# A change to a kernel

A Trainium2 kernel in raw Bass. Each change is traced through the code before it is run; then its result is given, and at the end why.

## The inputs

From the reference program:

~~~python
D_MODEL = 1024
BATCH = 1
SEQ = 256
DEPTH = 4
N_MIXERS = 3
HEAD_DIM = 64
N_HEADS = 12
MIX_WIDTH = N_HEADS * HEAD_DIM
N_MEM = 256
N_MEM_HEADS = 4
MEM_WIDTH = N_MEM_HEADS * HEAD_DIM
ROPE_DIM = HEAD_DIM // 4
ROPE_THETA = 500000.0
POS_OFFSET_RANGE = 8192
IDX_HEADS = 8
IDX_DIM = 64
TOPK_MAX = 256
QBLOCK_A = 64
DIL_PAIRS = ((128, 1), (512, 4), (2048, 16))
B_GROUP_HEADS = 4
B_V_DIM = MIX_WIDTH // B_GROUP_HEADS
MOBA_BLOCK = 256
MOBA_TOPK = 3
QBLOCK_C = 16
D_FF = -(-8 * D_MODEL // (3 * 256)) * 256
ALPHA = (2 * DEPTH) ** 0.25
BETA = (8 * DEPTH) ** -0.25
LN_EPS = 1e-5
WIDTH_A = 3 * MIX_WIDTH + IDX_HEADS * IDX_DIM + IDX_HEADS + IDX_DIM + MEM_WIDTH
WIDTH_BC = 3 * MIX_WIDTH + MEM_WIDTH
DEPTH_2 = 2
CHUNK = 64
D_MIX = D_MODEL
D_RET = D_MIX // 2
D_SB = D_MIX - D_RET
RET_HEADS = 4
RET_HEAD_DIM = D_RET // RET_HEADS
SB_HEADS = 8
SB_HEAD_DIM = D_SB // SB_HEADS
Q_BLOCK = 128
ROPE_BASE = 10000.0
EPS = 1e-6
ADA_SCALE = 0.2
D_IN = sum(SPLIT_SIZES)
def setup_inputs(seed=0):
    out = dict(first_inputs(seed))
    for name, value in second_inputs(seed + 1).items():
        if name != "x":
            out[name + "_2"] = value
    return out
def setup_inputs(seed=0):
    import zlib
    import numpy as np
    out = dict(_drawn_inputs(seed))
    spreads = {}
    factors = {'mem_ln_g': 8.0,
     'mem_ln_b': 8.0,
     'idx_kn_g': 8.0,
     'idx_kn_b': 8.0,
     'norm_g_2': 8.0,
     'b_ada_2': 3.584,
     'final_g_2': 2.796}
    for name, (base, spread) in spreads.items():
        noise = np.random.default_rng([zlib.crc32(name.encode()), seed]).standard_normal(out[name].shape)
        drawn = base * np.exp(spread * noise) if base else spread * noise
        out[name] = __import__('jax').numpy.asarray(drawn.astype(out[name].dtype))
    for name, factor in factors.items():
        out[name] = (out[name] * factor).astype(out[name].dtype)
    return out
~~~

## The kernel

This version passes the check below. Parts that the changes do not touch are left out, as marked.

~~~python
from collections import namedtuple
from contextlib import ExitStack
import numpy as np
import concourse.bass as bass
from concourse import mybir
F32 = mybir.dt.float32
F32R = mybir.dt.float32r
BF16 = mybir.dt.bfloat16
I32 = mybir.dt.int32
ALU = mybir.AluOpType
ACT = mybir.ActivationFunctionType
AX = mybir.AxisListType
P = 128
D = 1024
SEQ = 256
RB = SEQ // P
KC = D // P
KINDS = "ABCA"
LAST = len(KINDS) - 1
HD = 64
NH = 12
MIX = NH * HD
MEM_H = 4
MEMW = MEM_H * HD
IDX_H = 8
# ... lines 26 to 28 left out
TOPK = min(256, SEQ // 4)
# ... lines 30 to 32 left out
D_FF = 2816
FF_STEP = 256
FF_STEPS = D_FF // FF_STEP
ALPHA = float((2 * len(KINDS)) ** 0.25)
LN_EPS = 1e-5
DEPTH_2 = 2
CHUNK = 64
RET_H, RET_D = 4, 128
SB_H, SB_D = 8, 64
EPS_2 = 1e-6
ROPE_BASE = 10000.0
TW = 2048
BLK = 512
# ... lines 46 to 57 left out
    def hit(self, key=None, by=1):
        self.count += by
        if key is not None:
            self.value[key] = self.count
        return self.sem
    def at(self, key):
        return self.sem, self.value.get(key, -1)
    def now(self):
        return self.sem, self.count
class Ring:
    def __init__(self, sems, places):
        self.sems, self.places, self.uses = sems, places, 0
    def take(self):
        self.uses += 1
        return self.uses - 1
# ... lines 73 to 78 left out
    def out(self, use):
        return self.sem(use), use // len(self.places) + 1
# ... lines 81 to 83 left out
    def wait_ge(self, sem, value):
        assert value >= 0
        if self.seen.get(sem.num, 0) < value:
            self.e.wait_ge(sem, value)
            self.seen[sem.num] = value
# ... lines 89 to 95 left out
    def wait_ge(self, sem, value):
        pass
# ... lines 98 to 103 left out
Dots = namedtuple("Dots", "layer rb heads wide prob")
# ... lines 105 to 110 left out
class Plan:
    def __init__(self, gemm, wide, tr):
        self.gemms, self.wide, self.tr = gemm, wide, tr
        self.steps, self.tiles, self.ending = [], [], []
# ... lines 115 to 120 stand in the diff
        self.rets, self.sticks = {}, {}
        self.make()
    def add(self, what, job=None):
        self.steps.append((what, job))
# ... lines 125 to 127 left out
    def low(self):
        for _ in range(self.rounded):
            self.add("low")
        self.rounded = 0
    def split(self):
        self.low()
        if self.owed:
            self.owed -= 1
            self.high()
        self.owed, self.given_back = self.owed + self.given_back, 0
    def tile(self, *what):
        self.tiles.append(Tile(*what))
        return len(self.tiles) - 1
    def xt(self, gen, rb, groups=(0, 1)):
        if gen not in self.gens and gen[0] != "mem":
            self.before[gen] = self.gens[-1] if self.gens else None
            self.gens.append(gen)
        for g in groups:
            use = self.xt_uses[gen, rb, g] = self.tr.take()
            after = self.units[gen[1], rb][-1 if g else (2 if KINDS[gen[1]] == "B" else 1)] if gen[0] == "mix" else None
            self.add("xt", Xt(gen, rb, g, use, after))
    def gemm(self, t, rb, half, gen, ring, use, kind="block", prompt=False, part=None):
# ... lines 150 to 154 left out
        self.last[t] = rb
# ... lines 156 to 164 left out
    def beside(self, *generators):
        self.background[:] = [self.abreast(*self.background, *generators)]
    def drain(self):
        while self.background:
            self.step_background()
    def on(self):
        self.step_background()
        self.split()
    def ahead(self):
# ... lines 174 to 180 stand in the diff
            for rb in range(RB):
                if t == rb == 0:
                    self.gemm(t, rb, half, gen, "gemm", uses[rb], part=0)
                    self.xt(gen, 1)
                self.gemm(t, rb, half, gen, "gemm", uses[rb], part=1 if t == rb == 0 else None)
                if half:
# ... lines 187 to 193 stand in the diff
            t = self.tile(name, layer, cols, "half", 4 * half)
# ... lines 195 to 199 left out
    def group(self, blocks, gen, after, prompt=False, more=None):
# ... lines 201 to 204 left out
        for rb in range(RB):
# ... lines 206 to 220 left out
        for rb in range(RB):
# ... lines 222 to 224 left out
    def evacuate(self, where, silu=False, by=("act", "dve")):
        def then(rb, use, tile, ring="gemm"):
# ... lines 227 to 229 left out
        return then
# ... lines 231 to 236 stand in the diff
        while waiting or middle or oldest:
# ... lines 238 to 258 left out
    def take_prob(self, user):
        self.prob_user.append(user)
        return len(self.prob_user) - 1
    def memory_norm(self):
        for rb in range(RB):
# ... lines 264 to 272 left out
        for pair in PAIRS:
# ... lines 274 to 288 left out
    def memory_rows(self, g):
        def then():
# ... lines 291 to 294 left out
    def ada_tile(self):
        layer, c, half = self.ada_left.pop(0)
        t = self.tile("w_ada_2", layer, c * BLK, "half", 4 * half)
        row = 6 * layer + c
        if half:
            self.ada_tiles[row] = t
            self.add("ada_halves", row)
            self.ada_waiting.append(row)
    def ada_row(self):
        for row in self.ada_waiting:
# ... lines 305 to 310 stand in the diff
        for rb in range(RB):
            self.add("rope", ("qi", layer, rb))
        yield
        for rb in range(RB):
            self.add("ki_norm", (layer, rb))
        yield
        for rb in range(RB):
            self.turn("qi", layer, rb, range(4), "act")
        yield
        for rb in range(RB):
# ... lines 321 to 336 stand in the diff
            yield
        self.turn(what, layer, rb, range(0, 4), "act")
        self.turn(what, layer, rb, range(4, 6), "act" if KINDS[layer] == "A" else "dve")
    def turn_both(self, layer, what):
        for rb in range(RB):
# ... lines 342 to 358 left out
    def own_units(self, layer, rb):
        if KINDS[layer] == "B":
            return [self.unit(layer, rb, "dil", (h,)) for h in range(DIL_H)]
        per = 4 if rb else 6
# ... lines 363 to 372 left out
    def feed_forward(self, layer):
        gen, out = ("ff", layer), ("ln2", layer)
        acc = [self.wide.take() for _ in range(RB)]
        def gate(step):
            def then(rb, use, tile):
# ... lines 378 to 380 left out
        def turn(step):
            self.ff_turn[layer, step] = self.tr.take()
            self.add("turn_h", (layer, step))
        def down(step, t, rb, prompt=False, part=None):
# ... lines 385 to 415 left out
        for rb in range(RB):
# ... lines 417 to 458 left out
    def first_layer(self, layer):
        kind, gen, a, mix = KINDS[layer], ("in", layer), KINDS[:layer].count("A"), ("mix", layer)
        w_in = {"A": "w_in_a", "B": "w_in_b", "C": "w_in_c"}[kind]
        at = a if kind == "A" else 0
        def late():
# ... lines 464 to 467 left out
        def proj(c):
            by = ("act", "act" if kind == "A" and c < 3 else "dve")
            return w_in, at, ("proj", c), "half", self.evacuate(("proj", layer, c), by=by)
        def project(c):
            self.block(*proj(c)[:3], gen, proj(c)[-1])
        qi = (w_in, at, 3 * MIX, "half", self.evacuate(("qi", layer)))
        def queries(rb):
            def then():
# ... lines 476 to 481 left out
        def beside(hooks):
            uses = [self.gemms.take() for _ in range(RB)]
            for half in range(2):
                t = self.tile(w_in, at, None, "beside", 4 * half)
                for rb in range(RB):
                    self.gemm(t, rb, half, gen, "gemm", uses[rb], "beside")
                    if half:
                        beside_out(rb, uses[rb], t)
                    hooks[half][rb]()
        def first_columns(more):
            halves = [self.tile(w_in, at, 3 * MIX, "half", 4 * half) for half in range(2)]
            t = [self.tile(w_in, at, None, "beside", 4 * half) for half in range(2)]
            t_more = self.tile(*more[:4], 0)
            uses_more = []
            for rb in range(RB):
                use, use_ki = self.gemms.take(), self.gemms.take()
                uses_more.append(self.wide.take())
                for half in range(2):
# ... lines 500 to 522 stand in the diff
            self.drain()
            beside([[self.on, self.on], [self.memory_rows(0), self.on]])
# ... lines 525 to 534 left out
        self.out_and_forward(layer)
    def attention(self, layer, gen, keys, values, tail):
# ... lines 537 to 544 stand in the diff
            self.beside(units)
            self.step_background()
        def keys_turned(rb):
            def then():
                self.beside(self.turn_heads(layer, "k", rb, 2 if kind == "A" and rb == 0 else 1))
                self.step_background() if late else self.on()
            return then
# ... lines 552 to 561 stand in the diff
                self.gemm(tiles[half], n, half, gen, "gemm", use, sort)
                if half:
# ... lines 564 to 575 stand in the diff
        def first_turned():
            if kind == "A":
# ... lines 578 to 581 left out
        def turned():
            if kind == "B":
# ... lines 584 to 596 stand in the diff
        mix = ("mix", layer)
        key = ("ln1", layer)
        def sums(h):
            def then(rb, use, tile):
# ... lines 601 to 606 left out
        late = []
        def units_on():
# ... lines 609 to 614 stand in the diff
            self.xt(mix, 1, (0,))
# ... lines 616 to 624 stand in the diff
                self.add("load_kv", layer + 1)
        def rows_turned():
# ... lines 627 to 671 left out
    def stick_work(self, layer):
        units = [self.stick_breaking(layer, n) for n in range(SB_H // 2)]
# ... lines 674 to 677 left out
    def headed(self, units, steps):
        if steps:
            next(units[0])
            units[0] = self.begun(units[0])
        for _ in range(steps):
            yield
        yield from self.pipelined(units)
# ... lines 685 to 688 left out
    def second_layer(self, layer):
        gen, mix = ("sin", layer), ("sout", layer)
        def proj(c):
            return "w_in_2", layer, c * BLK, "half", self.evacuate(("proj2", layer, c), c % 4 == 3, ("act", "act" if c % 4 == 3 else "dve"))
        def project(c):
            self.block(*proj(c)[:3], gen, proj(c)[-1])
# ... lines 695 to 719 left out
        self.beside(self.pipelined([self.retention(layer, h) for h in range(RET_H)]))
        for c, what in ((4, "sq"), (5, "sk")):
# ... lines 722 to 728 left out
        def gate(rb):
            def then():
                self.on()
                if rb == 0:
                    self.drain()
# ... lines 734 to 742 left out
        self.drain()
        def sums(h):
            def then(rb, use, tile):
                late.append(Gated(layer, rb, h, tile, "gemm", use))
            return then
# ... lines 748 to 754 stand in the diff
        def first():
            self.split()
# ... lines 757 to 765 left out
        def third():
            if layer + 1 < DEPTH_2:
                self.xt(("sin", layer + 1), 0, (1,))
# ... lines 769 to 777 stand in the diff
    def make(self):
        self.load_norm("mem")
# ... lines 780 to 785 left out
        for layer in range(len(KINDS)):
# ... lines 787 to 793 stand in the diff
        self.place = {t: g for g, t in enumerate(self.places)}
        steps, highs, lows, done = [], iter(self.places), iter(self.places), 0
        for what, job in self.steps:
# ... lines 797 to 824 left out
    for i, (n, left, right, cols) in enumerate(work):
# ... lines 826 to 831 left out
    plan = K.plan
    if where[:2] == ("proj", 0) and where[2] > 1:
        for layer in range(1, len(KINDS)):
# ... lines 835 to 838 left out
        part, layer = where[2], where[1]
# ... lines 840 to 848 left out
def tensor_program(pe, K):
    e, plan, psum = pe.e, K.plan, K.psum
    def xt(j):
        stage, rb, g = j.gen[0], j.rb, j.g
        pe.wait_ge(*K.tr.free(j.use))
        if j.gen == ("in", 0):
            pe.wait_ge(*K.ld_ident.at(0))
            pe.wait_ge(*K.ld_x[rb].at(0))
            src = K.x[:, rb, :]
        elif stage in ("in", "ff"):
            pe.wait_ge(*K.biased.at((("ln1", j.gen[1]) if stage == "ff" else ("ln2", j.gen[1] - 1), rb, g)))
            src = K.x[:, rb, :]
        elif stage == "mem":
            pe.wait_ge(*K.biased.at(("mem", rb, g)))
            src = K.mem_rows[:, rb, :]
        elif stage == "mix":
            pe.wait_ge(*K.tr.out(j.after.out))
            src = K.mixed[:, rb, :]
        elif stage == "sin":
            pe.wait_ge(*K.modulated.at((j.gen[1], rb, g)))
            src = K.rows2[:, rb, :]
        else:
            pe.wait_ge(*(K.sb_gated.at((j.gen[1], rb)) if g else K.ret_gated.at((j.gen[1], rb))))
            src = K.rows2[:, rb, :]
        for c in range(4):
            m = e.transpose(psum[:, K.tr.place(j.use), c * P:c * P + P], src[:, (4 * g + c) * P:(4 * g + c + 1) * P],
                            K.ident[:, :])
        m.then_inc(K.turned.hit(j.use), 1)
    def idle(count):
        pe.wait_ge(*K.zeroed.at(0))
        for _ in range(count):
            e.matmul(psum[:, K.wide.place(0), :], K.zeros[:, 0:P], K.zeros[:, :], start=True, stop=True)
    def gemm(j):
        s, rb = plan.place[j.tile] % RING, j.rb
        hi, lo = K.w_hi[:, s, :], K.w_lo[:, s, :]
        pe.wait_ge(*K.halved(j.tile))
        if j.kind == "down":
            first, last = j.half == 0, j.half == FF_STEPS - 1
# ... lines 887 to 890 left out
            for h, c in ((h, c) for h in range(2) for c in parts):
                left = [v[:, c, rb * P:rb * P + P] for v in (K.ht_hi[j.half % 4], K.ht_lo[j.half % 4])]
# ... lines 893 to 898 stand in the diff
            w = {"beside": BESIDE, "queries": SEQ}.get(j.kind, BLK)
# ... lines 900 to 905 left out
            for k in range(4) if j.part is None else range(2 * j.part, 2 * j.part + 2):
# ... lines 907 to 910 left out
                first, last = kk == 0, kk == KC - 1
                if j.kind in BOTH:
                    for n in range(2):
                        dst, c = psum[:, bank, n * SEQ:n * SEQ + SEQ], at + rb * SEQ
                        cols = slice(c + n * P, c + n * P + P) if turned else slice(c, c + SEQ)
# ... lines 916 to 922 left out
        if j.part != 0:
            m.then_inc(K.multiplied.hit((j.tile, rb)), 1)
    def turn(j):
        rb, layer = j.rb, j.layer
        pe.wait_ge(*K.tr.free(j.use))
        if j.what in ("q", "k", "qi"):
            pe.wait_ge(*K.roped.at((j.what, layer, rb)))
        elif j.what == "ki":
            pe.wait_ge(*K.ki_doubled.at((layer, rb)))
        else:
            pe.wait_ge(*K.rotated.at((j.what, layer, rb)))
        src = K.turn_source(j.what, rb, layer)
        for n, c in enumerate(j.chunks):
            m = e.transpose(psum[:, K.tr.place(j.use), n * P:n * P + P], src[:, c * P:c * P + P], K.ident[:, :])
# ... lines 937 to 944 stand in the diff
            (n, head_cols(K.qit, h, j.rb * P, P), K.kit[HD * (h % 2):HD * (h % 2) + HD, 0:nk], None)
            for n, h in enumerate(j.heads)], nk)
# ... lines 947 to 954 stand in the diff
            if j.layer:
# ... lines 956 to 958 left out
            pe.wait_ge(*K.made(("qm", j.layer), 0))
# ... lines 960 to 978 left out
        for g, use in enumerate(j.turns):
# ... lines 980 to 991 left out
        for use in j.turns:
# ... lines 993 to 1013 left out
        layer, step = j
        use = plan.ff_turn[j]
        pe.wait_ge(*K.tr.free(use))
        for rb in range(RB):
# ... lines 1018 to 1031 left out
        for use in plan.turns["rq", j.layer] + plan.turns["rk", j.layer]:
# ... lines 1033 to 1050 left out
        for what in ("sq", "sk"):
            pe.wait_ge(*K.made((what, j.layer), j.pair // 2))
        pe.wait_ge(*K.wide.free(j.wide))
        for i, (key, qry) in enumerate(((0, 0), (1, 1), (0, 1))):
# ... lines 1055 to 1063 left out
        on = dict(start=False, skip_group_check=True)
# ... lines 1065 to 1089 left out
    for what, job in plan.steps:
        if what in pieces:
            pieces[what](job)
def scalar_program(act, K):
    e, plan, psum = act.e, K.plan, K.psum
# ... lines 1095 to 1107 left out
    def xt(j):
        hi = K.mt_hi if j.gen[0] == "mem" else K.xt_hi
        before = plan.before.get(j.gen)
        if before:
            act.wait_ge(*K.multiplied.at(plan.xt_last[before, j.rb]))
        act.wait_ge(*K.turned.at(j.use))
        e.activation(hi[:, 4 * j.g:4 * j.g + 4, j.rb * P:j.rb * P + P],
                     psum[:, K.tr.place(j.use), :].rearrange("p (c s) -> p c s", s=P),
                     ACT.Copy).then_inc(K.xt_high.hit(j.use), 1)
# ... lines 1117 to 1132 left out
        layer, rb, use, tile = j
# ... lines 1134 to 1136 left out
    def turn(j):
        if j.by != "act":
            return
        act.wait_ge(*K.turned.at(j.use))
        v = psum[:, K.tr.place(j.use), 0:len(j.chunks) * P]
        if len(j.chunks) > 1:
            v = v.rearrange("p (c s) -> p c s", s=P)
        e.activation(K.turn_to(j), v, ACT.Copy, scale=K.turn_scale(j.what)).then_inc(K.tr.sem(j.use), 1)
# ... lines 1145 to 1154 left out
    def dots(j):
        free_prob(j.prob)
        b = K.wide.place(j.wide)
        act.wait_ge(*K.scored.at(j.wide))
        e.activation(K.prob[j.prob % 2].rearrange("p (b c) -> p b c", b=2), psum[:, b:b + 2, :],
                     ACT.Relu).then_inc(K.wide.sem(j.wide), 1)
# ... lines 1161 to 1179 left out
        for g, use in enumerate(j.turns):
# ... lines 1181 to 1193 left out
        layer, step = j
        use = plan.ff_turn[j]
# ... lines 1196 to 1205 left out
    def rms(j):
        layer, rb = j
        for n in range(2):
            cols = slice(n * BLK, n * BLK + BLK)
# ... lines 1210 to 1218 left out
    def sb_scores(j):
# ... lines 1220 to 1223 left out
        if j.pair >= 2:
            act.wait_ge(*K.later_added.at((j.layer, j.pair - 2)))
        e.activation(buf, z, ACT.Abs).then_inc(K.softened.hit(), 1)
        act.wait_ge(*K.softened.now())
        e.activation(buf, buf, ACT.Exp, scale=-1.0).then_inc(K.softened.hit(), 1)
        act.wait_ge(*K.softened.now())
        e.activation(buf, buf, ACT.Ln, bias=1.0).then_inc(K.softened.hit((j.layer, j.pair)), 1)
    def sb_halves(j):
        act.wait_ge(*K.kept.at((j.layer, j.pair)))
        if j.pair >= 2:
            act.wait_ge(*K.later_added.at((j.layer, j.pair - 2)))
        e.activation(K.keep_hi[j.pair % 2], K.sb_buf[j.pair % 2],
                     ACT.Copy).then_inc(K.keep_high.hit((j.layer, j.pair)), 1)
    def sb_later(j):
        z = psum[:, K.wide.place(j.wide):K.wide.place(j.wide) + 2, 0:384]
        act.wait_ge(*K.later_added.at((j.layer, j.pair)))
        if j.pair >= 2:
            act.wait_ge(*K.turned.at(plan.sticks[j.layer, j.pair - 2].out))
        e.activation(K.sb_weight[j.pair % 2], z, ACT.Exp).then_inc(K.wide.sem(j.wide), 1)
# ... lines 1243 to 1252 stand in the diff
    act.wait_ge(*K.stored.now())
def vector_program(v, K):
    e, plan, psum = v.e, K.plan, K.psum
    halves = [slice(h * BLK, h * BLK + BLK) for h in range(2)]
    e.memset(K.zeros[:, :], 0.0).then_inc(K.zeroed.hit(0), 1)
    e.memset(K.half_neg[:, :], -0.5).then_inc(K.half_neg_set.hit(0), 1)
    def low(t):
        r, s, w = t % RAW, plan.place[t] % RING, K.width(t)
        if t < len(PIECES):
            for n, cols in enumerate(K.piece_cols(t)):
                v.wait_ge(*K.high.at((t, n)))
                e.tensor_tensor(K.w_lo[:, t, cols], K.w_raw[:, t, cols], K.w_hi[:, t, cols].bitcast(F32),
                                ALU.subtract).then_inc(K.taken.hit((t, n)), 1)
            return
        v.wait_ge(*K.high.at(t))
        e.tensor_tensor(K.w_lo[:, s, 0:w], K.w_raw[:, r, 0:w], K.w_hi[:, s, 0:w].bitcast(F32),
                        ALU.subtract).then_inc(K.taken.hit(t), 1)
# ... lines 1270 to 1287 left out
    def xt(j):
        hi, lo = (K.mt_hi, K.mt_lo) if j.gen[0] == "mem" else (K.xt_hi, K.xt_lo)
        at = (slice(None), slice(4 * j.g, 4 * j.g + 4), slice(j.rb * P, j.rb * P + P))
        v.wait_ge(*K.xt_high.at(j.use))
        e.tensor_tensor(lo[at], psum[:, K.tr.place(j.use), :].rearrange("p (c s) -> p c s", s=P), hi[at].bitcast(F32),
                        ALU.subtract).then_inc(K.tr.sem(j.use), 1)
    def rope_tables(_):
        two_pi, magic, pi = 2.0 * np.pi, 12582912.0, 3.1415925
        parts, rest = [], two_pi
# ... lines 1297 to 1305 left out
        for rb in range(RB):
            e.tensor_scalar(K.ang[:, rb, :], K.inv[:, :], K.pos[:, rb:rb + 1], None,
                            ALU.mult).then_inc(K.stepped.hit(), 1)
        ang, turn, cos = K.ang[:, :, :], K.turns[:, :, :], K.rope_c[:, :, :]
# ... lines 1310 to 1320 left out
        e.tensor_scalar(turn, cos, pi, -two_pi, ALU.is_gt, ALU.mult).then_inc(K.stepped.hit(), 1)
        v.wait_ge(*K.stepped.now())
        e.tensor_tensor(cos, cos, turn, ALU.add).then_inc(K.stepped.hit(), 1)
# ... lines 1324 to 1333 left out
    def mem_stats(rb):
        v.wait_ge(*K.ld_mem[rb].at(0))
        for h in range(2):
            e.bn_stats(K.stats[:, rb, 2 + h, :], K.mem_rows[:, rb, halves[h]]).then_inc(K.stepped.hit(), 1)
        aggregate(rb, 2, 1, "mem")
# ... lines 1339 to 1345 stand in the diff
        if j.last:
            m.then_inc(source.sem(j.use), 1)
# ... lines 1348 to 1353 left out
        key, rb = j
        aggregate(rb, 2, 0, key)
    def gain(j):
        key, rb = j
        at = int(key == "mem")
# ... lines 1359 to 1361 left out
        for h in range(2):
            row = rows[:, rb, halves[h]]
            e.scalar_tensor_tensor(out=row, in0=row, scalar=K.agg[:, rb, at, 0:1], in1=K.par[:, halves[h]],
                                   op0=ALU.subtract, op1=ALU.mult).then_inc(K.gained.hit((key, rb, h)), 1)
    def bias(j):
        key, rb = j
        at = int(key == "mem")
# ... lines 1369 to 1399 left out
        what, layer, rb = j
# ... lines 1401 to 1405 left out
        heads = IDX_H if what == "qi" else NH
# ... lines 1407 to 1409 left out
    def turn(j):
        if j.by != "dve":
            return
        dst, n = K.turn_to(j), len(j.chunks) * P
        v.wait_ge(*K.turned.at(j.use))
        e.tensor_scalar(dst, psum[:, K.tr.place(j.use), 0:n].rearrange("p (c s) -> p c s", s=P), K.turn_scale(j.what),
                        None, ALU.mult).then_inc(K.tr.sem(j.use), 1)
    def evac_ki(j):
        layer, rb, use, tile = j
# ... lines 1419 to 1425 left out
        layer, rb = j
# ... lines 1427 to 1430 left out
        layer, rb = j
        a, at = KINDS[:layer].count("A"), IDX_W + IDX_H
        ki, ki2 = K.idx[:, rb, at:at + HD], K.idx[:, rb, at + HD:at + 2 * HD]
# ... lines 1434 to 1446 left out
    def dots(j):
        rb, nk = j.rb, (j.rb + 1) * P
        v.wait_ge(*K.ld_causal.at(0))
        v.wait_ge(*K.wide.out(j.wide))
        for n, h in enumerate(j.heads):
            at = n % 2 * BLK + n // 2 * nk
            acc = K.score[:, rb, 0:nk] if h else K.causal[:, (1 - rb) * P:(1 - rb) * P + nk]
            v.wait_ge(*K.stepped.now())
            v.wait_ge(*K.dots_added.now())
            m = e.scalar_tensor_tensor(out=K.score[:, rb, 0:nk], in0=K.prob[j.prob % 2][:, at:at + nk],
                                       scalar=K.idx[:, rb, IDX_W + h:IDX_W + h + 1], in1=acc, op0=ALU.mult, op1=ALU.add)
            if n < len(j.heads) - 1:
                m.then_inc(K.stepped.hit(), 1)
        m.then_inc(K.dots_added.hit((j.layer, rb, j.heads[0])), 1)
    def top8(j):
        layer, n = j
        at = [K.score[:, rb, 0:(rb + 1) * P] for rb in range(RB)]
        v.wait_ge(*K.dots_added.now())
        v.wait_ge(*K.stepped.now())
        for rb in range(RB):
            e.max(K.top8[:, rb, :], at[rb]).then_inc(K.topped[rb].hit(), 1)
        for rb in range(RB):
# ... lines 1469 to 1472 left out
        for rb in range(RB):
# ... lines 1474 to 1504 left out
        for g, use in enumerate(j.turns):
# ... lines 1506 to 1531 left out
        use, at = plan.ff_turn[j], j[1] % 4
# ... lines 1533 to 1560 left out
        layer, rb = j
# ... lines 1562 to 1565 left out
        layer, rb = j
# ... lines 1567 to 1576 left out
        layer, c, rb = j
# ... lines 1578 to 1597 left out
        for rb in range(RB):
            e.bn_stats(K.stats[:, rb, h, :], rows[:, rb, :]).then_inc(K.stepped.hit(), 1)
        v.wait_ge(*K.stepped.now())
        for rb in range(RB):
            e.bn_aggr(K.agg[:, rb, h, :], K.stats[:, rb, h, :]).then_inc(K.stepped.hit(), 1)
        v.wait_ge(*K.stepped.now())
        for rb in range(RB):
# ... lines 1605 to 1608 left out
        for rb in range(RB):
# ... lines 1610 to 1612 left out
        layer, rb = j
# ... lines 1614 to 1634 left out
    def sb_halves(j):
# ... lines 1636 to 1643 left out
    def sb_gate(j):
        layer, rb = j
        row = K.rows2[:, rb, 512:1024]
        v.wait_ge(*K.tr.out(plan.sticks[layer, SB_H // 2 - 1].out))
        v.wait_ge(*K.tr.out(plan.sticks[layer, SB_H // 2 - 2].out))
        v.wait_ge(*K.made(("proj2", layer, 7), rb))
        e.tensor_tensor(row, row, K.part2(7)[:, rb, :], ALU.mult).then_inc(K.sb_gated.hit(j), 1)
    def add_gated(j):
# ... lines 1652 to 1655 left out
        v.wait_ge(*K.multiplied.at((j.tile, j.rb)))
        v.wait_ge(*K.wide.out(plan.rets[j.layer, RET_H - 1].wide))
        e.tensor_tensor(t, psum[:, source.place(j.use), :], K.gate_row[:, halves[j.h]],
# ... lines 1659 to 1664 stand in the diff
        e.scalar_tensor_tensor(out=K.x[:, rb, :], in0=K.x[:, rb, :], scalar=K.rstd[:, rb, 0:1], in1=K.shift_row(1),
                               op0=ALU.mult, op1=ALU.mult).then_inc(K.finished.hit(rb), 1)
    pieces = {"low": low, "ada_sum": ada_sum, "xt": xt, "rope_tables": rope_tables, "mem_stats": mem_stats,
              "residual": residual, "stats": stats, "gain": gain, "bias": bias, "evac": evac, "rope": rope, "turn": turn,
              "evac_ki": evac_ki, "ki_stats": ki_stats, "ki_norm": ki_norm, "dots": dots, "top8": top8,
              "choose": choose, "scores": scores, "recip": recip, "turn_prob": turn_prob, "weigh": weigh, "gate": gate,
# ... lines 1671 to 1677 stand in the diff
def gpsimd_program(pool, K):
    e, plan, T = pool.e, K.plan, K.T
# ... lines 1680 to 1684 left out
    for rb in range(RB):
        e.dma_start(K.mem_rows[:, rb, :], T["mem"][rb * P:rb * P + P, :]).then_inc(K.ld_mem[rb].hit(0, 16), 16)
# ... lines 1687 to 1693 left out
    def load_norm(key):
# ... lines 1695 to 1699 left out
        e.dma_start(K.par[:, 0:D], rows(g)).then_inc(K.ld_gain.hit(key, 16), 16)
# ... lines 1701 to 1721 left out
    def ki_stats(j):
        power(("ki", j[0]), j[1], 0, 1)
    def rms(j):
        power(("rms", j[0]), j[1], 0, 1)
    def ret_rstd(layer):
        for rb in range(RB):
# ... lines 1728 to 1763 left out
    def load_final(_):
        pool.wait_ge(*K.modulated.at((DEPTH_2 - 1, 1, 1)))
        e.dma_start(K.shift_row(1), rows(T["final_g_2"])).then_inc(K.ld_final.hit(0, 16), 16)
# ... lines 1767 to 1772 left out
    for what, job in plan.steps:
        if what in pieces:
            pieces[what](job)
def sync_program(sp, K):
    e, W = sp.e, K.T["weights"]
    e.dma_start(K.x[:, 0, :], K.T["x"][0:P, :]).then_inc(K.ld_x[0].hit(0, 16), 16)
    for t in range(len(PIECES)):
        for n in range(2):
            cols = slice(n * TW // 2, (n + 1) * TW // 2)
            e.dma_start(K.w_raw[:, t, cols], W[t][:, cols]).then_inc(K.first_raw[2 * t + n].hit(0, 16), 16)
        if t == 0:
            e.dma_start(K.x[:, 1, :], K.T["x"][P:SEQ, :]).then_inc(K.ld_x[1].hit(0, 16), 16)
    for t in range(len(PIECES), len(K.plan.tiles)):
        if t >= RAW:
# ... lines 1787 to 1792 stand in the diff
        self.T, self.out = T, out
        def sb(name, shape, dt=F32):
            return ctx.enter_context(nc.sbuf_tensor(name, shape, dt))
        def semaphore(name):
            return ctx.enter_context(nc.semaphore(name))
        def signal(name):
            s = Signal(semaphore(name))
            self.signals.append(s)
            return s
# ... lines 1802 to 1808 left out
        with ExitStack() as scope:
            scope.enter_context(nc.sbuf_tensor("below_memt", [P, 4096], F32))
            self.mt_hi = scope.enter_context(nc.sbuf_tensor("memt_high", [P, KC, SEQ], F32R))
            self.mt_lo = scope.enter_context(nc.sbuf_tensor("memt_low", [P, KC, SEQ], F32R))
        with ExitStack() as scope:
            scope.enter_context(nc.sbuf_tensor("below_ht", [P, 2048], F32))
# ... lines 1815 to 1817 left out
        with ExitStack() as scope:
            scope.enter_context(nc.sbuf_tensor("below_ada", [P, 12288], F32))
# ... lines 1820 to 1822 left out
        with ExitStack() as scope:
            scope.enter_context(nc.sbuf_tensor("below_keep_high", [P, 2048], F32))
            keep_hi = scope.enter_context(nc.sbuf_tensor("keep_high", [P, 2, 2, 384], F32R))
        with ExitStack() as scope:
            scope.enter_context(nc.sbuf_tensor("below_keep_low", [P, 8704], F32))
            keep_lo = scope.enter_context(nc.sbuf_tensor("keep_low", [P, 2, 2, 384], F32R))
        self.keep_hi, self.keep_lo = [[t[:, n, :, :] for n in range(2)] for t in (keep_hi, keep_lo)]
        arena = sb("arena", [P, 10240])
# ... lines 1831 to 1833 left out
        self.proj = arena[:, 0:5120].rearrange("p (r c) -> p r c", r=RB)
# ... lines 1835 to 1874 left out
        self.rstd = sb("norm_rstd", [P, RB, 4])
# ... lines 1876 to 1878 left out
        self.top8 = sb("top8", [P, RB, 8])
# ... lines 1880 to 1884 left out
        self.turns = sb("turns", [P, RB, ROPE_HALF])
# ... lines 1886 to 1894 left out
        self.sb_buf = [arena[:, 8704 + 768 * n:9472 + 768 * n].rearrange("p (n c) -> p n c", n=2) for n in range(2)]
        self.sqt, self.skt, self.rqt, self.rkt = [arena[:, 1024 * n:1024 * n + 1024].rearrange("p (c s) -> p c s", s=SEQ)
# ... lines 1897 to 1902 stand in the diff
        self.psum = ctx.enter_context(nc.psum_tensor("psum", [P, 8, BLK], F32))
        self.gemms = Ring([semaphore(f"product_{n}_out") for n in range(2)], (0, 1))
        self.wide = Ring([semaphore(f"wide_{n}_out") for n in range(2)], (2, 4))
        self.tr = Ring([semaphore(f"turn_{n}_out") for n in range(2)], (6, 7))
# ... lines 1907 to 1909 left out
        self.high, self.taken, self.multiplied = signal("w_high"), signal("w_taken"), signal("multiplied")
# ... lines 1911 to 1915 left out
        self.parked = {layer: signal(f"parked_{layer}") for layer in range(1, len(KINDS))}
# ... lines 1917 to 1920 left out
        self.ld_gain2, self.ld_final, self.stored = signal("ld_gain2"), signal("ld_final"), signal("stored")
# ... lines 1922 to 1926 left out
        self.inverse_root, self.gained, self.biased = signal("inverse_root"), signal("gained"), signal("biased")
# ... lines 1928 to 1935 left out
        self.mods_stored = [signal(f"mods_stored_{layer}") for layer in range(DEPTH_2)]
        self.squared, self.modulated = signal("squared"), signal("modulated")
# ... lines 1938 to 1944 stand in the diff
    def part2(self, c):
# ... lines 1946 to 1949 left out
        pair = next(pair for pair in PAIRS if layer in pair)
# ... lines 1951 to 1955 left out
    def shift_row(self, layer):
        return self.shift_rows[layer]
# ... lines 1958 to 1992 left out
        if what in ("qi", "ki"):
            return self.idx[:, rb, 0:IDX_W] if what == "qi" else self.idx[:, rb, IDX_W + IDX_H:IDX_W + IDX_H + 2 * HD]
        if what in ("q", "k"):
# ... lines 1996 to 1999 left out
        cols = slice(j.rb * P, j.rb * P + P)
# ... lines 2001 to 2010 left out
        K = Kernel(nc, ctx, T, out)
# ... lines 2012 to 2016 left out
        block = ctx.enter_context(nc.Block())
# ... lines 2018 to 2039 left out
    for n, (name, layer, cols, what, k0) in enumerate(order):
# ... lines 2041 to 2062 left out
        own = chunks(own)
# ... lines 2064 to 2079 left out
    half = RET_D // 2
# ... lines 2081 to 2119 left out
~~~

## The check

Each version is built for the chip and then run in the instruction-level simulator with its race detector on. The run must end, and the outputs must be finite and agree with the reference within bounds. A version can fail by a data race, a semaphore race, a deadlock, NaN or inf, wrong values, a read of memory that it has not written, or a refusal by the build. The simulator fills memory that was never written with NaN and refuses most reads of bytes that still belong to an earlier tile.

## Change 1, to the kernel above

~~~diff
--- before.py
+++ after.py
@@ -115,6 +115,7 @@
         self.owed, self.given_back, self.rounded, self.used, self.oldest = RING, 0, 0, {}, 0
         self.last, self.xt_uses, self.xt_last, self.before, self.gens = {}, {}, {}, {}, []
         self.blocks, self.ring_of, self.turns, self.units, self.unit_of = {}, {}, {}, {}, []
+        self.row_turns = {}
         self.prob_user, self.ff_turn, self.up_use, self.down_tile = [], {}, {}, {}
         self.ada_left = [(s, c, half) for s in range(DEPTH_2) for c in range(6) for half in range(2)]
         self.background, self.norms, self.ada_use, self.ada_tiles, self.ada_waiting = [], [], {}, {}, []
@@ -174,7 +175,7 @@
         if self.owed:
             self.owed -= 1
             self.high()
-    def block(self, name, layer, cols, gen, then, what="half", late=None):
+    def block(self, name, layer, cols, gen, then, what="half", late=None, hooks=None):
         uses = [self.gemms.take() for _ in range(RB)]
         for half in range(2):
             t = self.tile(name, layer, cols, what, 4 * half)
@@ -187,7 +188,7 @@
                     then(rb, uses[rb], t)
                 if late and not rb and not half:
                     late()
-                self.on()
+                hooks[2 * half + rb]() if hooks else self.on()
     def block_turned(self, name, layer, cols, gen, then):
         uses = [self.gemms.take() for _ in range(2)]
         for half in range(2):
@@ -231,6 +232,7 @@
     def turn(self, what, layer, rb, chunks, by):
         use = self.tr.take()
         self.turns.setdefault((what, layer), []).append(use)
+        self.row_turns.setdefault((what, layer, rb), []).append(use)
         self.add("turn", Turn(what, layer, rb, use, tuple(chunks), by))
     def pipelined(self, units):
         waiting, middle, oldest = list(units), None, None
@@ -305,6 +307,32 @@
             self.ada_use[row] = self.tr.take()
             self.add("ada", Ada(row, self.ada_use[row]))
         self.ada_waiting = []
+    def indexer_rows(self, layer, rb):
+        self.add("ki_stats", (layer, rb))
+        self.add("rope", ("qi", layer, rb))
+        yield
+        self.add("ki_norm", (layer, rb))
+        yield
+        self.turn("qi", layer, rb, range(4), "act")
+        yield
+        self.turn("ki", layer, rb, range(1), "act")
+    def dots(self, layer, rb):
+        per = 8 // (rb + 1)
+        for g in range(0, IDX_H, per):
+            heads = tuple(range(g, g + per))
+            self.add("dots", Dots(layer, rb, heads, self.wide.take(), self.take_prob(("dots", layer, rb, g))))
+            yield
+    def top_scores(self, layer):
+        for n in range(TOPK // 8):
+            self.add("top8", (layer, n))
+            if n % 2 if n < 6 else n < TOPK // 8 - 1:
+                yield
+        self.add("choose", layer)
+    def indexer_rest(self, layer):
+        yield from self.indexer_rows(layer, 1)
+        for rb in range(RB):
+            yield from self.dots(layer, rb)
+        yield from self.top_scores(layer)
     def indexer_work(self, layer):
         for rb in range(RB):
             self.add("ki_stats", (layer, rb))
@@ -321,16 +349,8 @@
             self.turn("ki", layer, rb, range(1), "act")
         yield
         for rb in range(RB):
-            per = 8 // (rb + 1)
-            for g in range(0, IDX_H, per):
-                heads = tuple(range(g, g + per))
-                self.add("dots", Dots(layer, rb, heads, self.wide.take(), self.take_prob(("dots", layer, rb, g))))
-                yield
-        for n in range(TOPK // 8):
-            self.add("top8", (layer, n))
-            if n % 2 if n < 6 else n < TOPK // 8 - 1:
-                yield
-        self.add("choose", layer)
+            yield from self.dots(layer, rb)
+        yield from self.top_scores(layer)
     def turn_heads(self, layer, what, rb, steps=1):
         self.add("rope", (what, layer, rb))
         for _ in range(steps):
@@ -500,23 +520,30 @@
                     self.gemm(halves[half], rb, half, gen, "gemm", use, prompt=True)
                     if half:
                         qi[-1](rb, use, halves[half])
-                    self.split()
+                    self.on()
                 self.gemm(t[0], rb, 0, gen, "gemm", use_ki, "beside", prompt=True)
                 self.split()
                 self.gemm(t[1], rb, 1, gen, "gemm", use_ki, "beside", prompt=True)
                 beside_out(rb, use_ki, t[1])
                 if rb == 0:
                     late()
+                    self.beside(self.indexer_rows(layer, 0))
                 else:
-                    self.beside(self.indexer_work(layer))
+                    self.drain()
+                    self.beside(self.indexer_rest(layer))
                 self.on()
                 self.gemm(t_more, rb, 0, gen, "wide", uses_more[rb], prompt=True)
                 self.on()
             self.second_half(more, gen, uses_more)
         if layer == 0:
+            def tables():
+                self.low()
+                self.add("rope_tables")
+            def split_late():
+                self.split()
+                self.owed += 1
             self.block(w_in, at, 3 * MIX, gen, qi[-1])
-            project(0)
-            self.add("rope_tables")
+            self.block(*proj(0)[:3], gen, proj(0)[-1], hooks=[tables, self.low, split_late, split_late])
             self.add("small")
             self.beside(self.memory_norm())
             project(1)
@@ -537,8 +564,8 @@
         kind, mix = KINDS[layer], ("mix", layer)
         own = [self.own_units(layer, rb) for rb in range(RB)]
         mem = [self.memory_unit(layer, rb) for rb in range(RB)]
-        ahead = 1 if kind == "B" else 0
-        units = self.headed(own[0] + own[1][:ahead] + mem[:1] + own[1][ahead:] + mem[1:], 1 if kind == "C" else 0)
+        ahead = 0 if kind == "C" else 1
+        units = self.headed(own[0] + own[1][:ahead] + mem[:1] + own[1][ahead:] + mem[1:], 0 if kind == "B" else 1)
         def begin():
             self.on()
             self.drain()
@@ -552,10 +579,10 @@
         late = kind == "A" and layer
         self.group([keys], gen, [[self.on, keys_turned(0)], [self.step_background if late else self.on, keys_turned(1)]], True)
         if kind == "A":
+            t = [self.tile(*values[:4], 4 * half) for half in range(2)]
             t_tail = [self.tile(tail[0], tail[1], None, "queries", 0)] * 2
         else:
-            t_tail = [self.tile(*tail[:4], 4 * half) for half in range(2)]
-        t = [self.tile(*values[:4], 4 * half) for half in range(2)]
+            t_tail, t = [[self.tile(*what[:4], 4 * half) for half in range(2)] for what in (tail, values)]
         def some(n, tiles, where, sort, hooks):
             use = self.gemms.take()
             for half in range(2):
@@ -564,12 +591,12 @@
                     self.evacuate(where, by=("act", "dve") if where[0] != "qm" else ("dve",) * 2)(n, use, tiles[half])
                 hooks[half]()
             return use
+        if kind != "A":
+            self.blocks[("qm", layer), 0] = some(1, t_tail, ("tail", layer), "tail", [self.on, begin])
+        some(0, t, ("proj", layer, 3), "block", [begin if kind == "A" else self.on, self.on])
         if kind == "A":
-            some(0, t_tail, ("qm", layer), "queries", [self.on, begin])
+            some(0, t_tail, ("qm", layer), "queries", [self.on] * 2)
         else:
-            self.blocks[("qm", layer), 0] = some(1, t_tail, ("tail", layer), "tail", [self.on, begin])
-        some(0, t, ("proj", layer, 3), "block", [self.on] * 2)
-        if kind != "A":
             use = some(0, t_tail, ("tail", layer), "tail", [self.on] * 2)
             for rb in range(RB):
                 self.blocks[("v", layer), rb] = use
@@ -584,13 +611,11 @@
                 self.step_background()
                 self.xt(mix, 0, (0,))
                 self.split()
-            if kind != "C":
                 self.step_background()
-            assert len(self.units[layer, 0]) == len(own[0]) + 1
-            self.xt(mix, 0, (1,))
-            if kind == "A":
-                self.split()
-            elif kind == "C":
+            if kind != "A":
+                assert len(self.units[layer, 0]) == len(own[0]) + 1
+                self.xt(mix, 0, (1,))
+            if kind != "B":
                 self.on()
         some(1, t, ("proj", layer, 3), "block", [first_turned, turned])
     def out_and_forward(self, layer):
@@ -609,6 +634,8 @@
             self.step_background()
             if KINDS[layer] == "B":
                 self.step_background()
+            if KINDS[layer] == "A":
+                self.xt(mix, 0, (1,))
             self.split()
         def first_rows():
             self.step_background()
@@ -616,9 +643,11 @@
             self.split()
         def last_rows():
             self.on()
+            if KINDS[layer] != "A":
+                self.drain()
+        def rest():
             self.drain()
             assert self.units[layer, 1][-1].kind == "mem"
-        def rest():
             self.split()
             self.norm(key, 0)
             if layer < LAST:
@@ -748,7 +777,7 @@
         late = []
         def added(n):
             self.add("add_gated", late[n])
-            if n % 2:
+            if n % 2 and (n < 2 or layer + 1 < DEPTH_2):
                 self.add("rms", (layer + 1, n // 2))
                 if layer + 1 < DEPTH_2:
                     self.add("modulate", (layer + 1, n // 2))
@@ -769,9 +798,13 @@
             else:
                 self.add("final", 0)
             added(2)
+            if layer + 1 == DEPTH_2:
+                self.add("final_gain", 0)
             self.split()
         def last():
             added(3)
+            if layer + 1 == DEPTH_2:
+                self.add("final_gain", 1)
             self.split()
         self.group([("w_out_2", layer, h * BLK, "half", sums(h)) for h in range(2)], mix,
                    [[self.split, self.split, first, second], [self.split, turned, third, last]], True)
@@ -787,7 +820,8 @@
             self.first_layer(layer)
         for layer in range(DEPTH_2):
             self.second_layer(layer)
-        self.add("final", 1)
+        self.add("rms", (DEPTH_2, 1))
+        self.add("final_halves")
         self.number()
     def number(self):
         self.places = [t for t, tile in enumerate(self.tiles) if tile.name != "w_ada_2"]
@@ -893,6 +927,8 @@
                 w = c * D + h * BLK
                 m = products(e, psum[:, K.wide.place(j.use) + h, :], left[0], left[1], hi[:, w:w + BLK],
                              lo[:, w:w + BLK], first and c == 0, last and c == 1)
+                if last and h == 0 and c == 1:
+                    m.then_inc(K.multiplied.hit((j.tile, rb, 0)), 1)
         else:
             ring = K.gemms if j.ring == "gemm" else K.wide
             bank, half = ring.place(j.use), j.half
@@ -937,8 +973,8 @@
         m.then_inc(K.turned.hit(j.use), 1)
     def dots(j):
         nk = (j.rb + 1) * P
-        for what in ("qi", "ki"):
-            for use in plan.turns[what, j.layer]:
+        for what, rb in [("qi", j.rb)] + [("ki", rb) for rb in range(j.rb + 1)]:
+            for use in plan.row_turns[what, j.layer, rb]:
                 pe.wait_ge(*K.tr.out(use))
         pe.wait_ge(*K.wide.free(j.wide))
         m = accumulate(e, score_pieces(K, j.wide, len(j.heads), nk, False), [
@@ -947,8 +983,9 @@
         m.then_inc(K.scored.hit(j.wide), 1)
     def scores(j):
         rb, nk = j.rb, unit_keys(j)
-        for use in plan.turns["q", j.layer] + plan.turns["k", j.layer]:
-            pe.wait_ge(*K.tr.out(use))
+        for what, r in [("q", rb)] + [("k", r) for r in range(rb + 1)] if j.kind != "mem" else ():
+            for use in plan.row_turns[what, j.layer, r]:
+                pe.wait_ge(*K.tr.out(use))
         pe.wait_ge(*K.wide.free(j.wide))
         pe.wait_ge(*K.ld_masks.at(0))
         if j.kind == "mem":
@@ -1243,10 +1280,18 @@
     def final(rb):
         act.wait_ge(*K.finished.at(rb))
         e.dma_start(K.out[rb * P:rb * P + P, :], K.x[:, rb, :]).then_inc(K.stored.hit(rb, 16), 16)
+    def final_halves(_):
+        act.wait_ge(*K.last_gained.at(1))
+        act.wait_ge(*K.inverse_root.at((("rms", DEPTH_2), 1)))
+        e.activation(K.last_rows[:, BLK:D], K.last_rows[:, BLK:D], ACT.Copy,
+                     scale=K.rstd[:, 1, 0:1]).then_inc(K.finished_last.hit(0), 1)
+        act.wait_ge(*K.finished_last.at(0))
+        e.dma_start(K.out[P:SEQ, BLK:D], K.last_rows[:, BLK:D]).then_inc(K.stored.hit(1, 16), 16)
     pieces = {"high": high, "xt": xt, "rope_tables": rope_tables, "constants": constants, "evac": evac, "evac_ki": evac_ki,
               "turn": turn, "dots": dots, "scores": scores, "turn_prob": turn_prob, "gate": gate, "turn_h": turn_h,
               "ada_halves": ada_halves, "rms": rms, "ret_weigh": ret_weigh, "sb_scores": sb_scores,
-              "sb_halves": sb_halves, "sb_later": sb_later, "final": final}
+              "sb_halves": sb_halves, "sb_later": sb_later, "final": final,
+              "final_halves": final_halves}
     for what, job in plan.steps:
         if what in pieces:
             pieces[what](job)
@@ -1339,7 +1384,7 @@
     def residual(j):
         row, source = K.x[:, j.rb, halves[j.h]], K.gemms if j.ring == "gemm" else K.wide
         bank = source.place(j.use) + (j.h if j.key[0] == "ln2" else 0)
-        v.wait_ge(*K.multiplied.at((j.tile, j.rb)))
+        v.wait_ge(*K.multiplied.at((j.tile, j.rb) if j.key[0] == "ln1" or j.h else (j.tile, j.rb, 0)))
         if j.key != ("ln1", 0):
             v.wait_ge(*K.biased.at((("ln1", j.key[1]) if j.key[0] == "ln2" else ("ln2", j.key[1] - 1), j.rb, j.h)))
         m = e.scalar_tensor_tensor(out=row, in0=row, scalar=ALPHA, in1=psum[:, bank, :], op0=ALU.mult, op1=ALU.add)
@@ -1659,6 +1704,18 @@
                         ALU.mult).then_inc(source.sem(j.use), 1)
         v.wait_ge(*source.out(j.use))
         e.tensor_tensor(row, row, t, ALU.add).then_inc(K.gated.hit((j.layer, j.rb, j.h)), 1)
+    def final_gain(n):
+        v.wait_ge(*K.ld_final.at(0))
+        v.wait_ge(*K.gated.at((DEPTH_2 - 1, 1, n)))
+        for pair in plan.sticks.values():
+            v.wait_ge(*K.later_added.at((pair.layer, pair.pair)))
+        e.tensor_tensor(K.last_rows[:, halves[n]], K.x[:, 1, halves[n]], K.shift_row(1)[:, halves[n]],
+                        ALU.mult).then_inc(K.last_gained.hit(n), 1)
+    def final_halves(_):
+        v.wait_ge(*K.last_gained.at(0))
+        v.wait_ge(*K.inverse_root.at((("rms", DEPTH_2), 1)))
+        e.tensor_scalar(K.last_rows[:, halves[0]], K.last_rows[:, halves[0]], K.rstd[:, 1, 0:1], None,
+                        ALU.mult).then_inc(K.finished.hit(1), 1)
     def final(rb):
         v.wait_ge(*K.inverse_root.at((("rms", DEPTH_2), rb)))
         v.wait_ge(*K.ld_final.at(0))
@@ -1671,7 +1728,7 @@
               "turn_h": turn_h, "ada_ones": ada_ones, "ada_halves": ada_halves, "ada": ada, "modulation": modulation, "norm_rows": norm_rows, "rms": rms,
               "modulate": modulate, "rotate": rotate, "ret_scores": ret_scores, "ret_norm": ret_norm,
               "ret_rstd": ret_rstd, "ret_gate": ret_gate, "sb_keep": sb_keep, "sb_tri": sb_tri, "sb_halves": sb_halves, "sb_weigh": sb_weigh,
-              "sb_gate": sb_gate, "add_gated": add_gated, "final": final}
+              "sb_gate": sb_gate, "add_gated": add_gated, "final": final, "final_gain": final_gain, "final_halves": final_halves}
     for what, job in plan.steps:
         if what in pieces:
             pieces[what](job)
@@ -1787,6 +1844,9 @@
             sp.wait_ge(*K.halved(t - RAW, True))
         w = K.width(t)
         e.dma_start(K.w_raw[:, t % RAW, 0:w], W[t][:, 0:w]).then_inc(K.raw[t % RAW].hit(t, 16), 16)
+    sp.wait_ge(*K.finished.at(1))
+    e.dma_start(K.out[P:SEQ, 0:BLK], K.last_rows[:, 0:BLK]).then_inc(K.stored_half.hit(0, 16), 16)
+    sp.wait_ge(*K.stored_half.at(0))
 PROGRAMS = (sync_program, tensor_program, scalar_program, vector_program, gpsimd_program)
 class Kernel:
     def __init__(self, nc, ctx, T, out):
@@ -1897,6 +1957,7 @@
                                                   for n in range(4)]
         self.decay = arena[:, 7168:8704].rearrange("p (h c) -> p h c", h=RET_H)
         self.rot_t = self.tmp2[:, 0:1024]
+        self.last_rows = arena[:, 0:1024]
         self.ret_cs = self.kn_par[:, :, :].rearrange("p a b -> p (a b)").rearrange("p (r c) -> p r c", r=RB)
         self.strict_b = masks[:, P:2 * P]
         self.kv_outside, self.mods_outside = T["kv_outside"], T["mods_outside"]
@@ -1938,7 +1999,8 @@
         self.ret_gated, self.sb_gated, self.gated = signal("ret_gated"), signal("sb_gated"), signal("gated")
         self.softened, self.kept, self.later_added = signal("softened"), signal("kept"), signal("later_added")
         self.keep_high, self.keep_low, self.tri_made = signal("keep_high"), signal("keep_low"), signal("tri_made")
-        self.finished = signal("finished")
+        self.finished, self.finished_last, self.last_gained = signal("finished"), signal("finished_last"), signal("last_gained")
+        self.stored_half = signal("stored_half")
         self.plan = Plan(self.gemms, self.wide, self.tr)
     def width(self, t):
         return KC // 2 * BESIDE if self.plan.tiles[t].what == "beside" else TW
~~~

### Trace

1. Hunks in order.
- Plan: new `row_turns`, keyed `(what, layer, rb)`, filled in `turn`.
- `block` gains `hooks`, indexed `2 * half + rb`.
- Indexer generators are split per row (`indexer_rows`, `dots`, `top_scores`, `indexer_rest`); the dots still take `wide` uses, banks 2-3 or 4-5.
- `first_columns`: one `split` becomes `on`, row 0 indexer work starts earlier.
- Layer 0: `rope_tables` moves into the hooks of projection 0; `split_late` adds to `owed`.
- `attention`: for kind A, `ahead` becomes 1, value tiles come before query tiles, and `begin` moves. `xt(mix, 0, (1,))` moves to `units_on`, and the drain moves from `last_rows` to `rest`.
- Ending: row 1 uses `final_gain` and `final_halves`.
- PE `gemm`: extra `multiplied` increment `(tile, rb, 0)`. PE `dots` and `scores`: narrower waits.
- Scalar, vector and sync: final halves. DVE `residual`: a different key for half 0.
- Kernel: `last_rows = arena[:, 0:1024]`, and signals `finished_last`, `last_gained`, `stored_half`.

2. The new `multiplied` increment. The loop is `for h in range(2) for c in parts`, and the hit sits under `last and h == 0 and c == 1`. On step 10 (`j.half == FF_STEPS - 1`) with both parts, the order is (0,0), (0,1), (1,0), (1,1); the hit is on (0,1) and the old hit on (1,1). If the parts were split by c, the c = 1 part still runs h = 0 before h = 1. No instruction receives both increments. Both increments come from TensorE, whose matmuls complete in program order by the TensorE page of the Trainium skill, so the count reaching the first value means bank `place + 0` is complete.

3. Does `residual` then collide in PSUM? It reads `bank = source.place(j.use) + j.h`, for example bank 2, while PE writes bank 3. The Trainium skill's PSUM page makes a collision per bank and quadrant, so different banks are safe. For ln1 the old key is kept, and for ln2 with h = 1 too. The three-part key exists for each final down tile and row.

4. PE `dots`. Row 0 has `nk = 128` and reads `kit[..., 0:128]` and the row 0 columns of `qit`. The waits cover qi row 0 and ki row 0. Row 1 has `nk = 256` and waits for qi row 1 and ki rows 0 and 1. Every column read is covered. Could a later copy overwrite columns still being read? The copy waits `turned.at(j.use)`, whose transpose follows earlier dots on PE, which completes in order. This closes.

5. PE `scores`. For own units the query row and key rows 0..rb match causal extents; the exact `unit_keys` is left out. Memory units drop these waits and keep `K.made(("qm", j.layer), 0)` and the load waits. Their operands are not the q or k turn outputs. In the unit order, memory unit 0 also follows own row 0 units, so the row 0 waits have been met by then.

6. Can the earlier dots deadlock on the `wide` ring? `uses_more` takes both places before the dots do, and these are freed only in `second_half`. After `beside(indexer_rest)`: `on` gives stats and rope; the second `on`, after the first half of `t_more` row 1, gives `ki_norm`; the third advance gives the qi turn; the fourth gives the ki turn and the first dots. The old generator reached dots at the fifth. The first dots want the place of `uses_more[0]`, whose second-half gemm should precede the third advance if `second_half` steps once per row. Its lines are left out, but the fourth advance comes after the row 0 product on that ordinary pattern.

7. Row 0 indexer work in `first_columns`: `beside(indexer_rows(layer, 0))` follows `beside_out(0, ...)`, so qi and ki of row 0 are already evacuated in plan order. At row 1, `drain()` finishes that generator before `indexer_rest`. The dots of row 0 thus follow their ki turn. Scores follow, then `top_scores`, as before.

8. Kind A attention. Row 0 has 12/6 = 2 own units and row 1 has 12/4 = 3. The order is own0, own0, own1, mem0, own1, own1, mem1. Does mem0 meet PE before the queries product? After `begin`, one `on` follows the second value half and one the first query half, then the last query product is emitted: three advances, against a fourth unit. Does own1's weighing meet PE before value row 1? Its score starts near the third pipelined turn and its weighing two later, while the second half of `some(1, t, ...)` follows the two query hooks and `first_turned`. The body of `pipelined` is left out; with one yield per turn the order holds, with a small margin.

9. `xt(mix, 0, (1,))` uses `units[layer, 0][-1]`, which must be mem0. mem0 moved one place later and the transpose moved into `units_on`, after one more background step. The assertion is gone for A, so this rests on a count whose lines are partly hidden. `rest` still drains and asserts for row 1.

10. Credits for weight splitting. `split` does `owed -= 1` and `high()`; `split_late` then does `owed += 1`. The first two hooks issue no high. If the replaced four `on` calls had spent credits, two or more credits stay over. Could a high be issued ahead of its ring slot and stall ScalarE before an evacuation PE needs? The bodies that give credits back (156-164) and that number the steps (797-824) are left out, so neither a stall nor its absence is shown. This stays the largest doubt. It would appear as a hang, not as wrong data, as long as `high` waits on its slot.

11. `rope_tables` earlier: both engines still meet it in one plan order, and it follows `self.low()`, so the pending low pieces are issued before the vector engine blocks on it. First use of the tables is later.

12. `last_rows` overlays `sqt` (arena 0:1024). Readers of `sqt` are the stick scores on PE. `final_gain` waits `later_added` for every stick, and each pair's later product follows its scores. The copies that wrote `sqt` precede those scores. The write is ordered. Each half is written before being read: DVE waits `last_gained.at(0)`, ScalarE `last_gained.at(1)`; that wait also covers same-engine visibility, which the Trainium skill says the DRAIN does not give.

13. Gain operands: `ld_final.at(0)` and `gated.at((1, 1, n))` cover `shift_row(1)` and `x` row 1. `add_gated` 2 and 3 are row 1, as `n // 2` shows. `rms` for row 1 is added once, in `make`, since `n < 2` fails for n = 3. Rstd is guarded on both engines by `inverse_root`. The arithmetic (x·g)·rstd equals the old product up to rounding.

14. Stores. `finished` is raised by DVE only: 1 for row 0, 2 for the row 1 half. ScalarE waits 1, sync waits 2. ScalarE's half goes through `finished_last`. `stored` reaches 32 and is awaited whole; `stored_half` reaches 16 on its own semaphore. The destinations are disjoint: columns 0:512 and 512:1024.

15. Weighing. The riskiest new memory access is the overlay write to `last_rows`, closed by the loop over `later_added`. The narrowed waits and the early residual close on columns, banks and PE order. What remains is a possible stall from the extra `owed` credits or from the shifted attention units, neither shown by printed lines. The forecast is a pass, with deadlock the next likeliest end.

Verdict before the run: it passes the check (chance of passing: 72 in 100).

### Result

The version deadlocked.

~~~text
DeadlockException: Deadlock detected!
simulate(): machine quiescent with 55 timeline(s) still parked — deadlock:
  core 0 I-10998: parked on SemWait { wait: SyncWait { sync_type: semaphore, id: 115, ant_name: Some("w_high"), wait_mode: sem_ge_imm, wait_value: Some(18), wait_reg: None }, receive_overhead_ns: 7 }
  core 0 I-13796: parked on SemWait { wait: SyncWait { sync_type: semaphore, id: 159, ant_name: Some("variance"), wait_mode: sem_ge_imm, wait_value: Some(3), wait_reg: None }, receive_overhead_ns: 35 }
  core 0 I-86: parked on SemWait { wait: SyncWait { sync_type: semaphore, id: 116, ant_name: Some("w_taken"), wait_mode: sem_ge_imm, wait_value: Some(18), wait_reg: None }, receive_overhead_ns: 0 }
[cut]
~~~

## Trying a fix

Step 10 names it: two runs of `split_late` mint two credits, so `high` likely waits for products still to come. `w_high` 18 and `w_taken` 18 are likely DVE's `low` and sync's reload, `variance` 3 GpSimd's; ScalarE's wait is cut off. Credits must come only from freed tiles.

~~~diff
--- before.py
+++ after.py
@@ -540,9 +540,6 @@
                 self.low()
                 self.add("rope_tables")
-            def split_late():
-                self.split()
-                self.owed += 1
             self.block(w_in, at, 3 * MIX, gen, qi[-1])
-            self.block(*proj(0)[:3], gen, proj(0)[-1], hooks=[tables, self.low, split_late, split_late])
+            self.block(*proj(0)[:3], gen, proj(0)[-1], hooks=[tables, self.low, self.split, self.split])
             self.add("small")
             self.beside(self.memory_norm())
~~~

With plain `split` in the last two hooks, every credit beyond the initial `RING` comes from a freed tile, so no `high` is placed before the product that frees its slot. The first two hooks only postpone highs, and later calls catch up. The risk is a product placed before its tile's `low`, or a fault in the later attention order or the ending, which the early hang hid. A pass is more likely than not. Chance of passing: 77 in 100.

The patched version passed the check.

The pass confirms that the invented credits caused the hang; which engine owned each wait stays a guess, and the patched version was not run on a chip. The patch cures the fault at its source and adds no wait. The two hooks that issue no high leave their credits unspent in `owed`, so some highs may stand later in the plan than before the change. That credits are returned only for freed slots leans on left-out lines.

## Why change 1 failed

The rule is the plan's own accounting. `owed` starts at `RING`, each `high()` in the printed `split` costs one credit, and `given_back` is what `split` adds to it. Before the change all four hooks of projection 0 were `self.on()`, which kept to that rule. The skipped splits call for no refund, because unspent credits stay in `owed`.

The Trainium skill (TensorE page) makes ScalarE a strict FIFO, so the same circular wait would hang a chip (not run). The circle itself is inferred: the body of ScalarE's `high` is left out, and its wait is cut from the message.

The trace in hindsight. Step 10 found the place and asked whether a high could be issued ahead of its ring slot, then left it open, and the trace forecast a pass. It named the `owed += 1`, but counted it together with the credits that the skipped hooks leave unspent ("If the replaced four `on` calls had spent credits"). The unspent ones are real credits and harmless. The surplus that matters is the one with no tile behind it. The printed `split`, the start value `RING` and the printed `if self.owed:` body ending in `self.high()` are enough to see the mismatch; where the stall lands depends on the left-out bodies.

The doubts of steps 8 and 9 about shifted attention units were not faults: the patched version keeps those lines and passes. The same holds for the early residual and the overlay in steps 2, 3 and 12. Step 15 ranked the extra credits together with the unit shift, although the patched version keeps the unit shift and passes.

To carry over. When a change to a planned, in-order schedule touches a credit counter that guards ring slots, check that every increment matches a slot actually freed; skipped spends already stay in the counter and need no refund.
